# A change to a kernel

A Trainium2 kernel in raw Bass. Each change is traced through the code before it is run; then its result is given, and at the end why.

## The inputs

From the reference program:

~~~python
D_MODEL = 1024
BATCH = 1
SEQ = 128
DEPTH = 2
DEC_BATCH = 1
DEC_SEQ = 512
PAST_LEN = 128
GRID_W = 64
HEAD_DIM = 64
N_HEADS_A = 8
N_KV_A = 2
N_HEADS_B = 8
N_KV_B = 2
A_WIDTH = N_HEADS_A * HEAD_DIM
B_WIDTH = N_HEADS_B * HEAD_DIM
KV_WIDTH_A = N_KV_A * HEAD_DIM
KV_WIDTH_B = N_KV_B * HEAD_DIM
C_WIDTH = 512
C_GROUPS = 4
C_GROUP_DIM = C_WIDTH // C_GROUPS
CHUNK = 128
BLOCK = 128
WINDOW = 128
N_BRANCH = 3
IN_WIDTH = 2 * A_WIDTH + 2 * KV_WIDTH_A + 2 * B_WIDTH + 2 * KV_WIDTH_B + 3 * C_WIDTH
ROPE_BASE = 10000.0
ROPE_FREQS = HEAD_DIM // 4
EPS = 1e-6
NEG_INF = -1e30
DEEPNORM_ALPHA = (2 * DEPTH) ** 0.25
DEEPNORM_BETA = (8 * DEPTH) ** -0.25
kernel_name = 'hybrid_flow_prefix_trunk_step'
_drawn_inputs = setup_inputs
def setup_inputs(seed: int = 0) -> dict:
    key = jax.random.key(seed)
    ks = jax.random.split(key, 32)
    nrm = lambda k, shape, s: jax.random.normal(k, shape, jnp.float32) * s
    D = D_MODEL
    cache_shape = (DEC_BATCH, DEPTH, PAST_LEN, N_KV_A, HEAD_DIM)
    return {
        'x_prompt': nrm(ks[0], (BATCH, SEQ, D), 1.0),
        'x_sample': nrm(ks[1], (DEC_BATCH, DEC_SEQ, D), 1.0),
        'cache_a_k': nrm(ks[2], cache_shape, 1.0),
        'cache_a_v': nrm(ks[3], cache_shape, 1.0),
        'cache_b_k': nrm(ks[4], (DEC_BATCH, DEPTH, PAST_LEN, N_KV_B, HEAD_DIM), 1.0),
        'cache_b_v': nrm(ks[5], (DEC_BATCH, DEPTH, PAST_LEN, N_KV_B, HEAD_DIM), 1.0),
        'c': nrm(ks[6], (DEC_BATCH, D), 1.0),
        'c_ctx': nrm(ks[7], (D,), 1.0),
        'w_mod': nrm(ks[8], (DEPTH, D, 3 * D), D ** -0.5),
        'b_mod': nrm(ks[9], (DEPTH, 3 * D), 0.02),
        'w_in': nrm(ks[10], (DEPTH, D, IN_WIDTH), D ** -0.5),
        'q_norm': 1.0 + nrm(ks[11], (DEPTH, HEAD_DIM), 0.02),
        'k_norm': 1.0 + nrm(ks[12], (DEPTH, HEAD_DIM), 0.02),
        'sink': nrm(ks[13], (DEPTH, N_HEADS_B), 0.5),
        'sgu_g': 1.0 + nrm(ks[14], (DEPTH, C_WIDTH), 0.02),
        'sgu_b': nrm(ks[15], (DEPTH, C_WIDTH), 0.02),
        'w_spatial': nrm(ks[16], (DEPTH, C_GROUPS, CHUNK, CHUNK), CHUNK ** -0.5),
        'b_spatial': nrm(ks[17], (DEPTH, C_GROUPS, CHUNK), 0.02),
        'w_proj_a': nrm(ks[18], (DEPTH, A_WIDTH, D), A_WIDTH ** -0.5 * DEEPNORM_BETA),
        'w_proj_b': nrm(ks[19], (DEPTH, B_WIDTH, D), B_WIDTH ** -0.5 * DEEPNORM_BETA),
        'w_proj_c': nrm(ks[20], (DEPTH, C_WIDTH, D), C_WIDTH ** -0.5 * DEEPNORM_BETA),
        'w_gate': nrm(ks[21], (DEPTH, D, N_BRANCH * D), D ** -0.5),
        'b_gate': nrm(ks[22], (DEPTH, N_BRANCH * D), 0.02),
        'w_out': nrm(ks[23], (DEPTH, D, D), D ** -0.5 * DEEPNORM_BETA),
        'ln_g': 1.0 + nrm(ks[24], (DEPTH, D), 0.02),
        'ln_b': nrm(ks[25], (DEPTH, D), 0.02),
    }
def setup_inputs(seed=0):
    import zlib
    import numpy as np
    out = dict(_drawn_inputs(seed))
    spreads = {}
    factors = {'cache_a_k': 8.0,
     'cache_a_v': 8.0,
     'cache_b_k': 8.0,
     'cache_b_v': 8.0,
     'q_norm': 8.0,
     'k_norm': 9.53,
     'sink': 59.109,
     'sgu_g': 24.467,
     'sgu_b': 24.123,
     'b_spatial': 23.631,
     'b_gate': 8.0}
    for name, (base, spread) in spreads.items():
        noise = np.random.default_rng([zlib.crc32(name.encode()), seed]).standard_normal(out[name].shape)
        drawn = base * np.exp(spread * noise) if base else spread * noise
        out[name] = __import__('jax').numpy.asarray(drawn.astype(out[name].dtype))
    for name, factor in factors.items():
        out[name] = (out[name] * factor).astype(out[name].dtype)
    return out
~~~

## The kernel

This version passes the check below. Parts that the changes do not touch are left out, as marked.

~~~python
from contextlib import ExitStack
import numpy as np
import concourse.bass as bass
from concourse import mybir
P = 128
F32 = mybir.dt.float32
F32R = mybir.dt.float32r
ALU = mybir.AluOpType
ACT = mybir.ActivationFunctionType
AX = mybir.AxisListType
D = 1024
DEPTH = 2
T = 5
LAT = T - 1
TOK = T * P
HALF = TOK // 2
HALF_D = D // 2
HD = 64
NKV = 2
GRP = 4
HEADS = NKV * GRP
KT_D = D // P
BW = 512
KT_B = BW // P
COLS = 256
UK = 4
RAW = 3
RING = 4
EPS = 1e-6
ALPHA = (2 * DEPTH) ** 0.25
NEG = -1e30
CACHE = T
SINK_ROW = 96
UNIT = 1024
BANKS = 8
IN_COLS = {"q_a": 0, "kv_a": 512, "g_a": 768, "q_b": 1280, "kv_b": 1792, "g_b": 2048, "u_c": 2560, "v_c": 3072, "g_c": 3584}
WIDTH = {"q_a": 512, "kv_a": 256, "q_b": 512, "kv_b": 256, "v_c": 512, "out0": 512, "out1": 512}
FIRST_MODS = (0, 4, 1, 5, 2, 6, 3, 7)
def key_slots(br, tile):
    if tile == 0:
        return [(0, None)]
    if br == "a":
        return [(s, None) for s in (1, 2, 3, 4, CACHE)]
    band = [(s, {-1: "before", 0: None, 1: "after"}[s - tile]) for s in (tile - 1, tile, tile + 1) if 1 <= s < T]
    return band + [(CACHE, None)]
def step_slots(br, g):
    if g >= HEADS:
        return [(0, 0, 0)]
    if br == "a":
        return [(s, 1, 4) for s in (CACHE, 1, 2, 3, 4)]
    return [(CACHE, 1, 4)] + [(s, max(1, s - 1), min(4, s + 1)) for s in (1, 2, 3, 4)]
def score_units(br, g):
    if g >= HEADS:
        return ["heads"]
    return [0, 1, 2, 3, "cache"] if br == "a" else [0, 1, 2, 3]
def chunks(stage, n):
    return [("cr", stage[1], stage, i, n) for i in range(n)]
def whole(stage):
    return chunks(stage, 1) + [stage]
SEQUENCE = (0, 1, 2, 3, 8, 4, 5, 6, 7, 9)
def attention(l, br, filler, lag):
    steps = [(g, i) for g in SEQUENCE for i in range(len(step_slots(br, g)))]
    units = {g: [("S", l, br, g, u) for u in range(len(score_units(br, g)))] for g in SEQUENCE}
    out = [*units[0], *units[1], ("row", l, br, 0)]
    filler = list(filler)
    per_step = -(-len(filler) // len(steps)) if filler else 0
    later = []
    def product(n):
        g, i = steps[n]
        out.append(("PV", l, br, g, i))
        if i == len(step_slots(br, g)) - 1:
            out.append(("O", l, br, g))
            if br == "b" and g != SEQUENCE[-1]:
                out.append(("es", l, br, SEQUENCE[SEQUENCE.index(g) + 1]))
            if g >= HEADS or g % 2:
                later.append([2, ("og", l, br, g)])
                later.append([4, ("ol", l, br, g)])
    def tick():
        for item in later:
            item[0] -= 1
        while later and later[0][0] <= 0:
            out.append(later.pop(0)[1])
    for n, (g, i) in enumerate(steps):
        at, count = SEQUENCE.index(g), len(step_slots(br, g))
        out.append(("ST", l, br, g, i))
        if br == "b" and n == 0:
            out.append(("es", l, br, g))
        if i == 0 and at + 1 < len(SEQUENCE):
            out.append(("row", l, br, SEQUENCE[at + 1]))
        if at + 2 < len(SEQUENCE):
            ahead = units[SEQUENCE[at + 2]]
            out.extend(ahead[len(ahead) * i // count:len(ahead) * (i + 1) // count])
        if n >= lag:
            product(n - lag)
        tick()
        out.extend(filler[:per_step])
        del filler[:per_step]
    for n in range(len(steps) - lag, len(steps)):
        product(n)
        tick()
    out.extend(event for _, event in later)
    return out + filler
def spread(main, extra):
    out, n = [], 0
    for i, e in enumerate(main):
        out.append(e)
        want = len(extra) * (i + 1) // len(main)
        out.extend(extra[n:want])
        n = want
    return out
def layer_order(l):
# ... lines 112 to 120 left out
    def mm(name):
        return [("mm", l, name, n) for n in range(KT_D * WIDTH[name] // UNIT)]
    def gate(br, c):
        return ("gT", l, br, c)
    def ins(name):
        return [("in", l, name, t) for t in range(T)]
    out.extend(mm("kv_a"))
    kv = ins("kv_a")
    out.extend(chunks(gate("a", 0), 2)[:1] + kv[0:1] + chunks(gate("a", 0), 2)[1:] + [gate("a", 0)] + kv[1:2])
    q = mm("q_a")
    out.extend([q[0], kv[2], ("kt", l, "a", 0), q[1], ("kt", l, "a", 1), kv[3], q[2], ("kt", l, "a", 2), kv[4], q[3],
                ("kt", l, "a", 3)])
    qs = ins("q_a")
    out.extend([qs[1], *whole(gate("a", 1)), ("kt", l, "a", 4), ("kt", l, "a", CACHE), qs[2], *whole(gate("a", 2)),
                ("qt", l, "a", 1), qs[3], *whole(gate("a", 3)), ("qt", l, "a", 2), qs[4], *whole(("z", l, 0, 0)),
                ("qt", l, "a", 3), qs[0], *whole(("z", l, 0, 1)), ("qt", l, "a", 4), ("qt", l, "a", 0)])
    out.append(("pool", 6, 7))
    filler = []
    for j in range(2, KT_D):
        filler.extend(chunks(("z", l, 0, j), 7))
        filler[-1] = (filler[-1], ("z", l, 0, j))
    out.extend(flat(attention(l, "a", filler, 3)))
    out.append(("pool", 0, 1, 2, 3, 4, 5, 6, 7))
    out.extend(mm("kv_b"))
    kv = ins("kv_b")
    out.extend(("sg", l, j) for j in range(2))
    out.extend([*kv[0:2], *whole(("y", l, 0, 0)), kv[2], *whole(("y", l, 0, 1))])
    out.extend(("sg", l, j) for j in range(2, KT_D))
    q = mm("q_b")
    out.extend([q[0], ("kt", l, "b", 0), ("kt", l, "b", 1), kv[3], q[1], ("kt", l, "b", 2), kv[4], q[2],
                ("kt", l, "b", 3), q[3]])
    qs = ins("q_b")
    out.extend([qs[1], *whole(("y", l, 0, 2)), ("kt", l, "b", 4), ("kt", l, "b", CACHE), qs[2], *whole(("y", l, 0, 3)),
                ("qt", l, "b", 1), qs[3], *whole(("y", l, 0, 4)), ("qt", l, "b", 2), qs[4], *whole(("y", l, 0, 5)),
                ("qt", l, "b", 3), qs[0], *whole(("y", l, 0, 6)), ("qt", l, "b", 4), *whole(("y", l, 0, 7)),
                ("qt", l, "b", 0)])
    for c in range(KT_B):
        out.extend(whole(gate("b", c)))
    out.extend(attention(l, "b", [], 3))
    out.append(("load", l, "late"))
    def gates(r):
        for j in range(0, KT_D, 2):
            mods = {0: [], 1: []}
            if r == 2:
                mods[0] = [("mod", l, 8 + j // 2)]
            if r == 1 and l + 1 < DEPTH:
                mods = {i: [("mod", l + 1, FIRST_MODS[j + i])] for i in range(2)}
            out.extend(whole(("z", l, r, j)))
            out.extend((*m, 0) for m in mods[0])
            if r == 2 and j == 2:
                out.append(("load", l, "x"))
            if r == 2 and j == 6:
                out.extend(whole(("z", l, r, j + 1)))
                out.extend((*m, 1) for m in mods[0])
                out.extend(whole(("y", l, r, j)))
                out.extend(("m", l, i) for i in range(j - 1))
                out.extend(whole(("y", l, r, j + 1)))
            else:
                out.extend(whole(("y", l, r, j)))
                out.extend((*m, 1) for m in mods[0])
                out.extend(whole(("z", l, r, j + 1)))
                out.extend((*m, 0) for m in mods[1])
                out.extend(whole(("y", l, r, j + 1)))
                out.extend((*m, 1) for m in mods[1])
            if r == 2:
                out.append(("bc", l, j // 2))
            out.extend(("col", *m[1:]) for i in range(2) for m in mods[i] if r == 1)
    gates(1)
    out.extend(mm("v_c"))
    vs = ins("v_c")
    for c in range(KT_B):
        out.extend(vs[c:c + 1])
        out.extend(whole(gate("c", c)))
    out.extend([vs[4], ("vn", l)])
    for c in range(KT_B):
        out.extend(whole(gate("u", c)))
    out.extend(("mix", l, g) for g in range(KT_B))
    gates(2)
    if l + 1 < DEPTH:
        out.append(("load", l + 1, "pack"))
    out.extend(("m", l, j) for j in range(KT_D - 3, KT_D))
    out.extend(mm("out0"))
    out.extend(("out", l, half, t) for half in range(2) for t in range(T))
    out.append(("end", l))
    return out
def flat(events):
    for e in events:
        if isinstance(e[0], tuple):
            yield from e
        else:
            yield e
def weight_units(order):
    units, users, freed = [], {}, []
    def add(what, event):
        units.append(what)
        freed.append(event)
        return len(units) - 1
# ... lines 218 to 231 left out
    return units, users, freed
def with_splits(order, freed, lag):
    count, out, started = len(freed), [], False
    due = {n: lag for n in range(RING)}
    turn = 0
# ... lines 237 to 251 left out
    units, users, freed = weight_units(order)
# ... lines 253 to 266 left out
ORDER, LOADS, SPLIT_LOAD, MOD_LOAD, USERS, FREED = complete_order()
def bank_plan():
    place, former, count, holder = {}, {}, [0] * BANKS, [None] * BANKS
    taken, busy = [-1] * BANKS, {}
    free_for_all = set(range(BANKS))
    now, turn = 0, {"S": 0, "ST": 0, "O": 0}
    def take(stage, banks, first=None, until=None):
        if first is None:
            options = [b for b in range(BANKS - banks + 1)
                       if all(b + i in free_for_all and b + i not in busy.values() for i in range(banks))]
            assert options, (stage, busy, now)
            first = min(options, key=lambda b: max(taken[b:b + banks]))
        mine = range(first, first + banks)
        assert not any(b in busy.values() for b in mine), (stage, busy)
        if until is not None:
            for i, b in enumerate(mine):
                busy[(until, i)] = b
        place[stage] = (first, count[first])
        count[first] += 1
        former[stage] = sorted({holder[b] for b in mine} - {None}, key=str)
        for b in mine:
            holder[b] = stage
            taken[b] = now
    for e in ORDER:
        now += 1
        kind = e[0]
        for key in [k for k in busy if k[0] == e]:
            taken[busy.pop(key)] = now
        if kind == "pool":
            free_for_all = set(e[1:])
        elif kind == "mod" and e[3] == 0:
            take(e[:3], 1, until=(*e[:3], 1))
        elif kind in ("col", "bc", "kt", "qt"):
            take(e, 1)
        elif kind in ("h", "mix"):
            take(e, 2)
        elif kind == "cr" and e[3] == 0:
            take(e[2], 2, until=e[2])
        elif kind == "mm" and e[3] == 0:
            for t in range(T):
                stage = ("out", e[1], 0, t) if e[2] == "out0" else ("in", e[1], e[2], t)
                take(stage, 1, until=stage)
        elif kind == "out" and e[2] == 1:
            take(e, 1)
        elif kind in ("S", "row"):
            take(e, 1, turn["S"] % 2)
            turn["S"] += 1
        elif kind == "ST":
            take(e, 1, 2 + turn["ST"] % 2)
            turn["ST"] += 1
        elif kind == "PV" and e[4] == 0:
            stage = ("O",) + e[1:4]
            take(stage, 1, 4 + turn["O"] % 2, until=stage)
            turn["O"] += 1
    return place, former
PLACE, FORMER = bank_plan()
def numbers():
    index, seen = {}, {}
    for e in ORDER:
        kind = e[0]
# ... lines 327 to 336 left out
        index[e] = seen.get(group, 0)
        seen[group] = index[e] + 1
    return index
NO = numbers()
USED_NO = {}
for _e in [e for e in ORDER if e[0] == "mm" and e[3] < KT_D * WIDTH[e[2]] // UNIT - 1]:
    USED_NO[_e] = len(USED_NO) + 1
STAGED_BEFORE_SQ = {}
# ... lines 345 to 350 left out
STEPS = [e for e in ORDER if e[0] == "ST"]
LAST_O = {e[1:3]: e for e in ORDER if e[0] == "O"}
PV_NO = {}
for _e in [e for e in ORDER if e[0] == "PV" and e[4] < len(step_slots(*e[2:4])) - 1]:
    PV_NO[_e] = len(PV_NO) + 1
def k_buffer(t):
    return 0 if t == 0 else 1 + (t - 1) % 2
# ... lines 358 to 377 left out
V_HI, O_DONE, OG_OF, MOD_USER = counts()
ROWS = [e for e in ORDER if e[0] == "row"]
OGS = [e for e in ORDER if e[0] == "og"]
O_STAGES = [e for e in ORDER if e[0] == "O"]
Y_SUMS = [e for e in ORDER if e[0] == "y" and e[2] > 0]
MODS = [e[:3] for e in ORDER if e[0] == "mod" and e[3] == 0]
ES = [e for e in ORDER if e[0] == "es"]
MIXES = [e for e in ORDER if e[0] == "mix"]
PACK = {"b_gate": 3 * KT_D, "norm": 2 * 2 * HD, "sink": HEADS, "cache_k": 2 * NKV * 2 * HD, "cache_v": 2 * P,
        "w_sp": KT_B * P, "b_sp": KT_B * P}
PACK_AT = {}
# ... lines 389 to 392 left out
PACK_SIZE = _at
CONST_SIZE = P + 2 * P + 2 * P + LAT * 2 * HD + 2 * KT_D + DEPTH * 2 * KT_D
def build(nc, a, outs):
    with ExitStack() as ctx:
        def sb(name, shape, dt=F32):
            return ctx.enter_context(nc.sbuf_tensor(name, shape, dt))
        def sem(name):
            return ctx.enter_context(nc.semaphore(name))
# ... lines 401 to 420 left out
        def part(name):
            return pack[:, PACK_AT[name]:PACK_AT[name] + PACK[name]]
# ... lines 423 to 436 left out
        rqk = sb("rqk", [P, 2, HEADS])
        top = sb("top", [P, 3, 2, GRP])
        one_row = sb("one_row", [P, 3, HD], F32R)
        at0 = (nc.sbuf_base + 63) // 64 * 64
        X0, M0, O0, A0 = 0, 20480, 40960, 61440
        ARENA = 53248
        sb("phase_memory", [P, (A0 + ARENA + 64) // 4])
        def at(name, offset, shape, dt=F32):
            size = int(np.prod(shape[1:])) * 4
            assert offset + size <= A0 + ARENA, name
            return nc.alloc_sbuf_tensor_at(name, shape, dt, offset=at0 + offset)
        x = at("x", X0, [P, T, D])
        p_f = at("p_f", X0, [P, 3, BW])
        p_hi = at("p_hi", X0 + 6144, [P, 3, BW], F32R)
        q_m = at("q_m", X0 + 12288, [P, 2, BW], F32R)
        o_inv = at("o_inv", X0 + 16384, [P, BW])
        square = at("square", X0, [P, 2, BW])
        rot_c = at("rot_c", X0 + 4096, [P, BW])
        rot_s = at("rot_s", X0 + 6144, [P, BW])
        q_st = at("q_st", X0 + 8192, [P, 3, BW])
        vn = at("vn", X0, [P, T, BW])
        xn = at("xn", M0, [P, T, D])
        merge = at("merge", M0, [P, KT_D, TOK])
        m_lo = at("m_lo", M0, [P, KT_D, TOK], F32R)
        o_hi = at("o_hi", O0, [P, KT_B, TOK], F32R)
        o_lo = at("o_lo", O0 + 10240, [P, KT_B, TOK], F32R)
        g_t = at("g_t", O0 + 10240, [P, KT_B, TOK])
        hf = at("hf", A0, [P, 2, TOK])
        q_t = at("q_t", A0, [P, HEADS, TOK], F32R)
        k_hi = at("k_hi", A0 + 20480, [P, NKV, TOK + P], F32R)
        k_lo = at("k_lo", A0 + 26624, [P, NKV, TOK + P], F32R)
        vv = at("vv", A0 + 32768, [P, T + 1, 2, 3, HD], F32R)
        p_lo = at("p_lo", A0 + 41984, [P, 3, BW], F32R)
        o_sum = at("o_sum", A0 + 48128, [P, 2, BW])
        sink_row = slice(SINK_ROW, SINK_ROW + 1)
        es, es_hi, es_lo = o_inv[sink_row, :], q_m[sink_row, 0, :], q_m[sink_row, 1, :]
        sgu_g = at("sgu_g", A0, [P, BW])
        sgu_b = at("sgu_b", A0 + 2048, [P, BW])
        c_out = at("c_out", A0 + 4096, [P, 2, TOK])
        m_hi = at("m_hi", A0, [P, KT_D, TOK], F32R)
        gate_bc = at("gate_bc", A0 + 20480, [P, 2, D])
        ln_g_bc = at("ln_g_bc", A0 + 28672, [P, D])
        ln_b_bc = at("ln_b_bc", A0 + 32768, [P, D])
        b_modg_bc = at("b_modg_bc", A0 + 36864, [P, D])
        scaled = at("scaled", A0 + 36864, [P, 2, BW])
        sg = at("sg", A0 + 40960, [P, 2, TOK])
        gy = at("gy", A0 + 46080, [P, 2, TOK])
        x_mid = nc.dram_tensor("x_mid", (T * P, D), F32).ap()
        ps = ctx.enter_context(nc.psum_tensor("ps", [P, BANKS, 512], F32))
        def slot(b, banks=2):
            return ps[:, b:b + banks, :].rearrange("p b n -> p (b n)")
        x_loaded, const_loaded = sem("x_loaded"), sem("const_loaded")
# ... lines 489 to 495 left out
        drained = [sem(f"drained{i}") for i in range(BANKS)]
# ... lines 497 to 501 left out
        es_hi_made, es_lo_made, ones_ready, pv_done = (sem(n) for n in ("es_hi_made", "es_lo_made", "ones_ready", "pv_done"))
# ... lines 503 to 508 left out
        class Tally:
            def __init__(self, step):
                self.step, self.n = step, {}
            def did(self, instruction, semaphore=None):
                s = semaphore or self.step
                instruction.then_inc(s, 1)
                self.n[s.name] = self.n.get(s.name, 0) + 1
                return s, self.n[s.name]
        def wait_filled(eng, stage):
            s, k = PLACE[stage]
            eng.wait_ge(filled[s], k + 1)
            return s
        def wait_drained(eng, stage):
            s, k = PLACE[stage]
            eng.wait_ge(drained[s], k + 1)
        def raw_at(n):
            return n % RAW, 16 * (n // RAW + 1)
        def head_rows(g):
            return slice(HD * (g % 2), HD * (g % 2) + HD)
        def og_part(tile, g):
            return tile[:, g // 2, P:TOK] if g < HEADS else tile[:, 2 * (g - HEADS):2 * (g - HEADS) + 2, 0:P]
        def og_sum(n, g):
            return o_sum[:, n % 2, :] if g < HEADS else o_sum[:, n % 2, 0:2 * P].rearrange("p (c n) -> p c n", c=2)
        def v_blocks(slot_key, kv):
            two = slice(kv, kv + 2)
            return tuple(vv[:, slot_key, n, two, :].rearrange("p s d -> p (s d)") for n in range(2))
        def o_rows(kv):
            return slice(HD * kv, HD * kv + HD)
        with nc.Block() as block:
            @block.sync
            def _(sp):
                splits = 0
                for n in range(len(LOADS)):
                    r, _ = raw_at(n)
                    if n >= RAW:
                        before = LOADS[n - RAW]
                        if before[0] == "mod":
                            if before[3] == 0:
                                sp.wait_ge(mod_half, MODS.index(before[:3]) + 1)
                            else:
                                wait_filled(sp, before[:3])
                        else:
                            splits += 1
# ... lines 552 to 554 left out
                for t in range(T):
                    sp.wait_ge(x_done, T * last + t + 1)
                    dst = outs["y_prompt"][0] if t == 0 else outs["y_sample"][0, (t - 1) * P:t * P, :]
                    sp.dma_start(dst, x[:, t, :]).then_inc(final, 16)
                sp.wait_ge(final, 16 * T)
            @block.tensor
            def _(pe):
                tally = Tally(None)
                did = tally.did
                def begin(stage):
                    for f in FORMER[stage]:
                        wait_drained(pe, f)
                    return PLACE[stage][0]
                def split_product(out, st_hi, st_lo, mv_hi, mv_lo, start, stop):
                    pe.matmul(out, st_hi, mv_hi, start=start, stop=False)
                    pe.matmul(out, st_hi, mv_lo, start=False, stop=False)
                    return pe.matmul(out, st_lo, mv_hi, start=False, stop=stop)
                def tile_product(stage, u, k_first, width, acts, ready):
                    t, b = stage[3], PLACE[stage][0]
                    hi, lo = acts
                    for k in range(UNIT // width):
                        kk = k_first + k
                        if ready is not None:
                            pe.wait_ge(ready, stage[1] * KT_D + kk + 1)
                        cols, tok = slice(k * width, (k + 1) * width), slice(t * P, (t + 1) * P)
                        last = split_product(ps[:, b, 0:width], hi[:, kk, tok], lo[:, kk, tok],
                                             w_hi[:, u % RING, cols], w_lo[:, u % RING, cols], kk == 0, kk == KT_D - 1)
                    return last
# ... lines 583 to 621 left out
                for e in ORDER:
# ... lines 623 to 726 left out
                    elif kind == "ST":
# ... lines 728 to 730 left out
                        s = begin(e)
                        n = NO[("row",) + e[1:4]]
                        if i == 0:
                            wait_drained(pe, ("row",) + e[1:4])
                        key = slice(slot_key * P, (slot_key + 1) * P)
                        if g < HEADS:
                            cols = slice((t0 - 1) * P, t1 * P)
                            q = q_t[:, g, t0 * P:(t1 + 1) * P]
                            masks = [(t, m) for t in range(t0, t1 + 1) for k, m in key_slots(br, t) if k == slot_key and m]
                        else:
                            cols = slice(0, BW)
                            q = q_t[:, kv * GRP:(kv + 1) * GRP, 0:P]
                            masks = []
                        pe.matmul(ps[:, s, cols], k_hi[:, kv, key], q, start=True, stop=False)
                        last = pe.matmul(ps[:, s, cols], k_lo[0:HD + 1, kv, key], q_m[0:HD + 1, n % 2, cols],
                                         start=False, stop=not masks)
                        for t, m in masks:
                            last = pe.matmul(ps[:, s, (t - 1) * P:t * P], ident_r[:, :], mask_r[:, 1 if m == "before" else 0, :],
                                             start=False, stop=(t, m) == masks[-1])
                        did(last, filled[s])
                    elif kind == "PV":
                        _, l, br, g, i = e
                        step = ("ST",) + e[1:]
                        ends = i == len(step_slots(br, g)) - 1
                        slot_key, t0, t1 = step_slots(br, g)[i]
                        kv = g // GRP if g < HEADS else g - HEADS
                        stage = ("O", l, br, g)
                        b = begin(stage) if i == 0 else PLACE[stage][0]
                        cols = slice((t0 - 1) * P, t1 * P) if g < HEADS else slice(0, BW)
                        n = NO[step]
                        high, low = v_blocks(slot_key, kv)
                        pe.wait_ge(p_hi_made, n + 1)
                        pe.matmul(ps[:, b, cols], high, p_hi[:, n % 3, cols], start=i == 0, stop=False)
                        pe.matmul(ps[:, b, cols], low, p_hi[:, n % 3, cols], start=False, stop=False)
                        pe.wait_ge(p_lo_made, n + 1)
                        last = pe.matmul(ps[:, b, cols], high, p_lo[:, n % 3, cols], start=False, stop=ends and br == "a")
                        if ends and br == "b":
                            n = NO[("es", l, br, g)]
                            pe.wait_ge(es_lo_made, n + 1)
                            one = one_row[SINK_ROW:SINK_ROW + 1, kv:kv + 2, :].rearrange("p s d -> p (s d)")
                            pe.matmul(ps[:, b, :], one, es_hi, start=False, stop=False)
                            last = pe.matmul(ps[:, b, :], one, es_lo, start=False, stop=True)
                        did(last, filled[b] if ends else pv_done)
                    elif kind == "mix":
                        _, l, g = e
                        s = begin(e)
                        pe.wait_ge(vn_ready, T * (l + 1))
                        for t in range(T):
                            last = pe.matmul(slot(s)[:, t * P:(t + 1) * P], vn[:, t, g * P:(g + 1) * P], w_sp_t[:, g, :],
                                             start=True, stop=True)
                        did(last, filled[s])
                    elif kind == "out" and e[2] == 1:
                        begin(e)
                        for n, u in enumerate(USERS[("out1", e[1])]):
                            if e[3] == 0:
                                pe.wait_ge(w_ready, u + 1)
# ... lines 787 to 789 left out
            def _(act):
                tally = Tally(act_step)
                did = tally.did
                def load(sm, dst, src):
                    act.dma_start(dst, src).then_inc(sm, 16)
                load(const_loaded, consts[:, :], a["consts"])
                for t in range(T):
# ... lines 797 to 802 left out
                def split_hi(n):
                    r, full = raw_at(SPLIT_LOAD[n])
                    act.wait_ge(raw_full[r], full)
                    if n >= RING:
                        free = FREED[n - RING]
                        if free in USED_NO:
                            act.wait_ge(w_used, USED_NO[free])
                        elif free[0] == "mm":
                            wait_filled(act, ("out", free[1], 0, T - 1) if free[2] == "out0" else ("in", *free[1:3], T - 1))
                        else:
                            wait_filled(act, free)
                    did(act.activation(w_hi[:, n % RING, :], raw[:, r, :], ACT.Copy), hi_made)
                def normalise(l, t):
                    act.wait_ge(nmr_ready, T * l + t + 1)
                    did(act.activation(x[:, t, :], x[:, t, :], ACT.Identity, bias=nmr[:, t:t + 1], scale=rstd[:, t:t + 1]),
                        x_normed)
                for e in ORDER:
# ... lines 820 to 830 left out
                    elif kind == "load" and e[2] == "x":
                        l = e[1]
                        wait_filled(act, ("mix", l, KT_B - 1))
                        if l:
                            act.wait_ge(x_kept, 16 * T)
# ... lines 836 to 891 left out
                    elif kind == "ST":
# ... lines 893 to 895 left out
                        if n >= 3:
# ... lines 897 to 900 left out
                            else:
                                wait_filled(act, ("O",) + product[1:4])
                        _, t0, t1 = step_slots(br, g)[i]
                        cols = slice((t0 - 1) * P, t1 * P) if g < HEADS else slice(0, BW)
                        did(act.activation(p_f[:, n % 3, cols], ps[:, s, cols], ACT.Exp), drained[s])
                        wait_drained(act, e)
                        did(act.activation(p_hi[:, n % 3, cols], p_f[:, n % 3, cols], ACT.Copy), p_hi_made)
                    elif kind == "es":
                        _, l, br, g = e
                        n = NO[e]
                        row = ("row",) + e[1:]
                        wait_drained(act, row)
                        if n:
                            wait_filled(act, ("O",) + ES[n - 1][1:])
                        heads = [(slice(0, BW), g)] if g < HEADS else [(slice(i * P, (i + 1) * P), (g - HEADS) * GRP + i)
                                                                      for i in range(GRP)]
                        for cols, head in heads:
                            tok = did(act.activation(es[:, cols], q_m[HD:HD + 1, NO[row] % 2, cols].bitcast(F32), ACT.Exp,
                                                     bias=sink[SINK_ROW:SINK_ROW + 1, head:head + 1]))
                        act.wait_ge(*tok)
                        did(act.activation(es_hi, es, ACT.Copy), es_hi_made)
                    elif kind == "og":
                        _, l, br, g = e
                        n = NO[e]
                        act.wait_ge(og_ready, n + 1)
                        if (l, br) != (0, "a") and g == 1:
                            wait_filled(act, ("y", l - (br == "a"), 2 if br == "a" else 0, KT_D - 1))
                        did(act.activation(og_part(o_hi, g), og_sum(n, g), ACT.Copy), o_hi_made)
                    elif kind == "gT":
                        _, l, br, c = e
# ... lines 931 to 933 left out
                        if c == 0 and (l or br != "a"):
                            before = {"a": ("y", l - 1, 2, KT_D - 1), "b": ("y", l, 0, KT_D - 1), "c": ("y", l, 1, KT_D - 1)}[br]
                            wait_filled(act, before)
                        did(act.activation(g_t[:, c, :].rearrange("p (b n) -> p b n", b=2), ps[:, s:s + 2, 0:HALF], ACT.Silu),
                            drained[s])
# ... lines 939 to 974 left out
            def _(dve):
# ... lines 976 to 979 left out
                def after(token):
                    dve.wait_ge(*token)
                def ask_rstd(instruction):
                    asked[0] += 1
                    return did(instruction, var_ready)
                def await_rstd():
                    dve.wait_ge(rstd_ready, asked[0])
                def moments(t, halves):
                    for n, src in enumerate(halves):
                        tok = did(dve.bn_stats(bn[:, t, n, :], src))
                    after(tok)
                    return dve.bn_aggr(mv[:, t, :], bn[:, t, 0:len(halves), :])
                def drain(instruction, stage):
                    did(instruction, drained[PLACE[stage][0]])
                    wait_drained(dve, stage)
                def rotate(dst, src, tab, heads, dup, stage):
                    half = HD // 2
                    rc = rot_c[:, 0:heads * HD].rearrange("p (h d) -> p h d", h=heads)
# ... lines 998 to 1069 left out
                def apply_ln_g(l, t):
                    dve.wait_ge(x_normed, T * l + t + 1)
                    did(dve.tensor_tensor(x[:, t, :], x[:, t, :], ln_g_bc[:, :], ALU.mult), x_scaled)
# ... lines 1073 to 1075 left out
                for e in ORDER:
# ... lines 1077 to 1185 left out
                    elif kind == "S":
# ... lines 1187 to 1199 left out
                        if i == len(units) - 1:
                            for earlier in range(len(units)):
                                wait_drained(dve, ("S", l, br, g, earlier))
                            if br == "a" and g < HEADS:
                                did(dve.tensor_tensor(best, best, top[:, c, 1, :], ALU.max), top_ready)
                            elif br == "a":
                                did(dve.tensor_scalar(best, best, 1.0, None, ALU.mult), top_ready)
                            elif g < HEADS:
                                did(dve.tensor_scalar(best, best, sink[:, g:g + 1], None, ALU.max), top_ready)
                            else:
                                did(dve.tensor_tensor(best, best, sink[:, (g - HEADS) * GRP:(g - HEADS + 1) * GRP], ALU.max),
                                    top_ready)
                    elif kind == "row":
                        _, l, br, g = e
                        n = NO[e]
                        s = PLACE[e][0]
                        if g < HEADS:
                            src, dst = q_t[0:HD, g, P:TOK], q_m[0:HD, n % 2, :]
                        else:
                            kv = g - HEADS
                            src = q_t[0:HD, kv * GRP:(kv + 1) * GRP, 0:P]
                            dst = q_m[0:HD, n % 2, :].rearrange("p (h n) -> p h n", h=GRP)
                        if n >= 2:
                            before = ROWS[n - 2]
                            wait_filled(dve, ("ST",) + before[1:] + (len(step_slots(*before[2:])) - 1,))
                            if before[2] == "b":
                                dve.wait_ge(es_hi_made, NO[("es",) + before[1:]] + 1)
                        did(dve.tensor_copy(dst, src))
                        wait_filled(dve, e)
                        did(dve.tensor_scalar(q_m[HD:HD + 1, n % 2, :], ps[0:1, s, :], -1.0, None, ALU.mult), drained[s])
                    elif kind == "es":
                        n = NO[e]
                        dve.wait_ge(es_hi_made, n + 1)
                        did(dve.tensor_tensor(es_lo, es, es_hi, ALU.subtract), es_lo_made)
                    elif kind == "O":
                        _, l, br, g = e
                        b = wait_filled(dve, e)
                        n = NO[OG_OF[e]]
                        if n >= 2:
                            dve.wait_ge(o_done, O_DONE[("ol",) + OGS[n - 2][1:]])
                        kv = g // GRP if g < HEADS else g - HEADS
                        mine, sums = o_rows(kv), o_rows(1 - kv)
                        if NO[e]:
                            wait_drained(dve, O_STAGES[NO[e] - 1])
                        after(did(dve.reciprocal(o_inv[0:HD, :], ps[sums, b, :])))
                        if g < HEADS:
                            did(dve.tensor_tensor(o_sum[head_rows(g), n % 2, :], ps[mine, b, :], o_inv[0:HD, :], ALU.mult),
                                drained[b])
                        else:
                            for odd in range(2):
# ... lines 1250 to 1254 left out
                    elif kind == "gT" and e[2] == "u":
                        _, l, _, c = e
                        s = wait_filled(dve, e)
                        if c == 0:
                            wait_drained(dve, ("gT", l, "c", KT_B - 1))
                        g2 = g_t[:, c, :].rearrange("p (b n) -> p b n", b=2)
                        did(dve.tensor_tensor(g2, ps[:, s:s + 2, 0:HALF], g2, ALU.mult), drained[s])
# ... lines 1262 to 1314 left out
            def _(pool):
# ... lines 1316 to 1318 left out
                def root(out, src, eps):
                    asked[0] += 1
                    pool.wait_ge(var_ready, asked[0])
                    n = out.shape[-1]
                    pool.wait_ge(*did(pool.tensor_scalar(with_eps[:, 0:n], src, eps, None, ALU.add)))
                    did(pool.tensor_tensor(out, with_eps[:, 0:n], minus_half[:, 0:n], ALU.pow), rstd_ready)
                def add_ln_b(l, t):
                    pool.wait_ge(x_scaled, T * l + t + 1)
                    did(pool.tensor_tensor(x[:, t, :], x[:, t, :], ln_b_bc[:, :], ALU.add), x_done)
# ... lines 1328 to 1387 left out
_OUTS = {"y_prompt": (1, P, D), "y_sample": (1, 4 * P, D), "state_a_k": (1, DEPTH, P, NKV, HD),
         "state_a_v": (1, DEPTH, P, NKV, HD), "state_b_k": (1, DEPTH, P, NKV, HD), "state_b_v": (1, DEPTH, P, NKV, HD)}
PLAIN = ("x_prompt", "x_sample", "b_mod", "sgu_g", "sgu_b", "ln_g", "ln_b")
def rope_constants():
    grid_w, freqs, n = 64, HD // 4, 4 * P
    row = np.repeat(np.arange(n // grid_w, dtype=np.float32), grid_w)
    col = np.tile(np.arange(grid_w, dtype=np.float32), n // grid_w)
    inv = np.power(np.float32(10000.0), -np.arange(freqs, dtype=np.float32) / np.float32(freqs))
    ang = np.concatenate([row[:, None] * inv, col[:, None] * inv], axis=-1)
    c, s = np.cos(ang), np.sin(ang)
    both = np.stack([np.concatenate([c, c], -1), np.concatenate([-s, s], -1)], axis=1)
    return np.ascontiguousarray(both.reshape(4, P, 2, HD).transpose(1, 0, 2, 3)).astype(np.float32)
def k_tiles(w):
    return w.reshape(-1, P, w.shape[-1]).transpose(1, 0, 2)
# ... lines 1402 to 1432 left out
    def over_partitions(v):
        return np.broadcast_to(v.reshape(1, -1), (P, v.size))
# ... lines 1435 to 1459 left out
def kernel(**inputs):
# ... lines 1461 to 1468 left out
    for name, v in laid.items():
        v = np.ascontiguousarray(v)
        arrays[f"in_{name}"] = v
        args[name] = nc.dram_tensor(f"in_{name}", v.shape, mybir.dt.from_np(v.dtype), kind="ExternalInput").ap()
    for name, shape in _OUTS.items():
        outs[name] = nc.dram_tensor(name, shape, F32, kind="ExternalOutput").ap()
    build(nc, args, outs)
    r = _run(nc, [arrays], core_ids=[0])
    return tuple(r.results[0][name] for name in _OUTS)
~~~

## The check

Each version is built for the chip and then run in the instruction-level simulator with its race detector on. The run must end, and the outputs must be finite and agree with the reference within bounds. A version can fail by a data race, a semaphore race, a deadlock, NaN or inf, wrong values, a read of memory that it has not written, or a refusal by the build. The simulator fills memory that was never written with NaN and refuses most reads of bytes that still belong to an earlier tile. The race detector takes semaphore waits and drains, with what follows from them, as order. Queue order serves between TensorE's matmuls and transposes, except in the row-tile case below; on another engine it does not order a compute instruction's write after an earlier compute instruction's read, whatever the distance. It also counts as data races, when nothing orders them, two engines on one PSUM bank and 32-partition quadrant, reads included; two matmuls from different row tiles of one tiling mode into one bank and quadrant; and two Pool instructions in which different Q7 cores both read or both write the same 16 partitions, the cores being counted from each operand's start partition. A wait on an engine's compute instruction covers its earlier compute instructions. Most reads of SBUF or PSUM bytes last written under another tensor's name are refused, padding included.

## Change 1, to the kernel above

~~~diff
--- before.py
+++ after.py
@@ -58,46 +58,55 @@
 def whole(stage):
     return chunks(stage, 1) + [stage]
 SEQUENCE = (0, 1, 2, 3, 8, 4, 5, 6, 7, 9)
-def attention(l, br, filler, lag):
+def attention(l, br, filler, lag, row_ahead, score_ahead):
     steps = [(g, i) for g in SEQUENCE for i in range(len(step_slots(br, g)))]
-    units = {g: [("S", l, br, g, u) for u in range(len(score_units(br, g)))] for g in SEQUENCE}
-    out = [*units[0], *units[1], ("row", l, br, 0)]
+    first = {g: steps.index((g, 0)) for g in SEQUENCE}
+    early = {n: [] for n in range(-1, len(steps))}
+    start = -1
+    for g in SEQUENCE:
+        units = [("S", l, br, g, u) for u in range(len(score_units(br, g)))]
+        end = max(first[g] - score_ahead, -1)
+        for i, e in enumerate(units):
+            early[start + (end - start) * (i + 1) // len(units)].append(e)
+        early[max(first[g] - row_ahead, -1)].append(("row", l, br, g))
+        start = end
+    for n in early:
+        early[n].sort(key=lambda e: (e[0] == "S", SEQUENCE.index(e[3])) if n >= 0 else (SEQUENCE.index(e[3]), e[0] == "row"))
     filler = list(filler)
     per_step = -(-len(filler) // len(steps)) if filler else 0
-    later = []
+    out, later = list(early[-1]), []
+    if br == "b":
+        out.extend(("es", l, br, g) for g in SEQUENCE[:1])
     def product(n):
         g, i = steps[n]
         out.append(("PV", l, br, g, i))
         if i == len(step_slots(br, g)) - 1:
-            out.append(("O", l, br, g))
-            if br == "b" and g != SEQUENCE[-1]:
-                out.append(("es", l, br, SEQUENCE[SEQUENCE.index(g) + 1]))
+            at = SEQUENCE.index(g)
+            later.append([1, ("O", l, br, g)])
+            if br == "b" and at + 2 < len(SEQUENCE):
+                later.append([1, ("es", l, br, SEQUENCE[at + 2])])
             if g >= HEADS or g % 2:
-                later.append([2, ("og", l, br, g)])
-                later.append([4, ("ol", l, br, g)])
+                later.append([3, ("og", l, br, g)])
+                later.append([5, ("ol", l, br, g)])
     def tick():
         for item in later:
             item[0] -= 1
-        while later and later[0][0] <= 0:
-            out.append(later.pop(0)[1])
+        for item in [i for i in later if i[0] <= 0]:
+            out.append(item[1])
+            later.remove(item)
     for n, (g, i) in enumerate(steps):
-        at, count = SEQUENCE.index(g), len(step_slots(br, g))
         out.append(("ST", l, br, g, i))
-        if br == "b" and n == 0:
-            out.append(("es", l, br, g))
-        if i == 0 and at + 1 < len(SEQUENCE):
-            out.append(("row", l, br, SEQUENCE[at + 1]))
-        if at + 2 < len(SEQUENCE):
-            ahead = units[SEQUENCE[at + 2]]
-            out.extend(ahead[len(ahead) * i // count:len(ahead) * (i + 1) // count])
+        out.extend(early[n])
+        if br == "b" and n == first[SEQUENCE[1]] - row_ahead:
+            out.append(("es", l, br, SEQUENCE[1]))
+        tick()
         if n >= lag:
             product(n - lag)
-        tick()
         out.extend(filler[:per_step])
         del filler[:per_step]
     for n in range(len(steps) - lag, len(steps)):
+        tick()
         product(n)
-        tick()
     out.extend(event for _, event in later)
     return out + filler
 def spread(main, extra):
@@ -139,7 +148,7 @@
     for j in range(2, KT_D):
         filler.extend(chunks(("z", l, 0, j), 7))
         filler[-1] = (filler[-1], ("z", l, 0, j))
-    out.extend(flat(attention(l, "a", filler, 3)))
+    out.extend(flat(attention(l, "a", filler, 3, 2, 4)))
     out.append(("pool", 0, 1, 2, 3, 4, 5, 6, 7))
     out.extend(mm("kv_b"))
     kv = ins("kv_b")
@@ -156,16 +165,19 @@
                 ("qt", l, "b", 0)])
     for c in range(KT_B):
         out.extend(whole(gate("b", c)))
-    out.extend(attention(l, "b", [], 3))
+    out.extend(attention(l, "b", [], 3, 2, 4))
     out.append(("load", l, "late"))
     def gates(r):
         for j in range(0, KT_D, 2):
+            mix = [("mix", l, KT_B - 1)] if (r, j) == (2, 0) else []
             mods = {0: [], 1: []}
             if r == 2:
                 mods[0] = [("mod", l, 8 + j // 2)]
             if r == 1 and l + 1 < DEPTH:
                 mods = {i: [("mod", l + 1, FIRST_MODS[j + i])] for i in range(2)}
-            out.extend(whole(("z", l, r, j)))
+            out.extend(whole(("z", l, r, j)) + mix)
+            if mix:
+                out.extend(whole(("z", l, r, 1)))
             out.extend((*m, 0) for m in mods[0])
             if r == 2 and j == 2:
                 out.append(("load", l, "x"))
@@ -178,7 +190,8 @@
             else:
                 out.extend(whole(("y", l, r, j)))
                 out.extend((*m, 1) for m in mods[0])
-                out.extend(whole(("z", l, r, j + 1)))
+                if not mix:
+                    out.extend(whole(("z", l, r, j + 1)))
                 out.extend((*m, 0) for m in mods[1])
                 out.extend(whole(("y", l, r, j + 1)))
                 out.extend((*m, 1) for m in mods[1])
@@ -187,14 +200,12 @@
             out.extend(("col", *m[1:]) for i in range(2) for m in mods[i] if r == 1)
     gates(1)
     out.extend(mm("v_c"))
-    vs = ins("v_c")
+    out.extend([*ins("v_c"), ("vn", l)])
     for c in range(KT_B):
-        out.extend(vs[c:c + 1])
         out.extend(whole(gate("c", c)))
-    out.extend([vs[4], ("vn", l)])
     for c in range(KT_B):
         out.extend(whole(gate("u", c)))
-    out.extend(("mix", l, g) for g in range(KT_B))
+        out.extend(("mix", l, c - 1) for _ in range(c > 0))
     gates(2)
     if l + 1 < DEPTH:
         out.append(("load", l + 1, "pack"))
@@ -275,7 +286,7 @@
             options = [b for b in range(BANKS - banks + 1)
                        if all(b + i in free_for_all and b + i not in busy.values() for i in range(banks))]
             assert options, (stage, busy, now)
-            first = min(options, key=lambda b: max(taken[b:b + banks]))
+            first = min(options, key=lambda b: (b % banks, max(taken[b:b + banks])))
         mine = range(first, first + banks)
         assert not any(b in busy.values() for b in mine), (stage, busy)
         if until is not None:
@@ -309,7 +320,7 @@
         elif kind == "out" and e[2] == 1:
             take(e, 1)
         elif kind in ("S", "row"):
-            take(e, 1, turn["S"] % 2)
+            take(e, 1, (0, 1, 6, 7)[turn["S"] % (2 if e[2] == "a" else 4)])
             turn["S"] += 1
         elif kind == "ST":
             take(e, 1, 2 + turn["ST"] % 2)
@@ -448,8 +459,8 @@
         x = at("x", X0, [P, T, D])
         p_f = at("p_f", X0, [P, 3, BW])
         p_hi = at("p_hi", X0 + 6144, [P, 3, BW], F32R)
-        q_m = at("q_m", X0 + 12288, [P, 2, BW], F32R)
-        o_inv = at("o_inv", X0 + 16384, [P, BW])
+        q_m = at("q_m", X0 + 12288, [P, 3, BW], F32R)
+        o_inv = at("o_inv", X0 + 18432, [P, BW])
         square = at("square", X0, [P, 2, BW])
         rot_c = at("rot_c", X0 + 4096, [P, BW])
         rot_s = at("rot_s", X0 + 6144, [P, BW])
@@ -469,7 +480,9 @@
         p_lo = at("p_lo", A0 + 41984, [P, 3, BW], F32R)
         o_sum = at("o_sum", A0 + 48128, [P, 2, BW])
         sink_row = slice(SINK_ROW, SINK_ROW + 1)
-        es, es_hi, es_lo = o_inv[sink_row, :], q_m[sink_row, 0, :], q_m[sink_row, 1, :]
+        es = o_inv[sink_row, :]
+        es_halves = [(q_m[sink_row, 0, :], q_m[sink_row, 1, :])]
+        es_halves.append(tuple(k_lo[sink_row, v, 0:BW] for v in range(NKV)))
         sgu_g = at("sgu_g", A0, [P, BW])
         sgu_b = at("sgu_b", A0 + 2048, [P, BW])
         c_out = at("c_out", A0 + 4096, [P, 2, TOK])
@@ -742,7 +755,7 @@
                             q = q_t[:, kv * GRP:(kv + 1) * GRP, 0:P]
                             masks = []
                         pe.matmul(ps[:, s, cols], k_hi[:, kv, key], q, start=True, stop=False)
-                        last = pe.matmul(ps[:, s, cols], k_lo[0:HD + 1, kv, key], q_m[0:HD + 1, n % 2, cols],
+                        last = pe.matmul(ps[:, s, cols], k_lo[0:HD + 1, kv, key], q_m[0:HD + 1, n % 3, cols],
                                          start=False, stop=not masks)
                         for t, m in masks:
                             last = pe.matmul(ps[:, s, (t - 1) * P:t * P], ident_r[:, :], mask_r[:, 1 if m == "before" else 0, :],
@@ -768,6 +781,7 @@
                             n = NO[("es", l, br, g)]
                             pe.wait_ge(es_lo_made, n + 1)
                             one = one_row[SINK_ROW:SINK_ROW + 1, kv:kv + 2, :].rearrange("p s d -> p (s d)")
+                            es_hi, es_lo = es_halves[n % 2]
                             pe.matmul(ps[:, b, :], one, es_hi, start=False, stop=False)
                             last = pe.matmul(ps[:, b, :], one, es_lo, start=False, stop=True)
                         did(last, filled[b] if ends else pv_done)
@@ -911,14 +925,16 @@
                         row = ("row",) + e[1:]
                         wait_drained(act, row)
                         if n:
-                            wait_filled(act, ("O",) + ES[n - 1][1:])
+                            act.wait_ge(es_lo_made, n)
+                        if n >= 2:
+                            wait_filled(act, ("O",) + ES[n - 2][1:])
                         heads = [(slice(0, BW), g)] if g < HEADS else [(slice(i * P, (i + 1) * P), (g - HEADS) * GRP + i)
                                                                       for i in range(GRP)]
                         for cols, head in heads:
-                            tok = did(act.activation(es[:, cols], q_m[HD:HD + 1, NO[row] % 2, cols].bitcast(F32), ACT.Exp,
+                            tok = did(act.activation(es[:, cols], q_m[HD:HD + 1, NO[row] % 3, cols].bitcast(F32), ACT.Exp,
                                                      bias=sink[SINK_ROW:SINK_ROW + 1, head:head + 1]))
                         act.wait_ge(*tok)
-                        did(act.activation(es_hi, es, ACT.Copy), es_hi_made)
+                        did(act.activation(es_halves[n % 2][0], es, ACT.Copy), es_hi_made)
                     elif kind == "og":
                         _, l, br, g = e
                         n = NO[e]
@@ -1214,22 +1230,23 @@
                         n = NO[e]
                         s = PLACE[e][0]
                         if g < HEADS:
-                            src, dst = q_t[0:HD, g, P:TOK], q_m[0:HD, n % 2, :]
+                            src, dst = q_t[0:HD, g, P:TOK], q_m[0:HD, n % 3, :]
                         else:
                             kv = g - HEADS
                             src = q_t[0:HD, kv * GRP:(kv + 1) * GRP, 0:P]
-                            dst = q_m[0:HD, n % 2, :].rearrange("p (h n) -> p h n", h=GRP)
-                        if n >= 2:
-                            before = ROWS[n - 2]
+                            dst = q_m[0:HD, n % 3, :].rearrange("p (h n) -> p h n", h=GRP)
+                        if n >= 3:
+                            before = ROWS[n - 3]
                             wait_filled(dve, ("ST",) + before[1:] + (len(step_slots(*before[2:])) - 1,))
                             if before[2] == "b":
                                 dve.wait_ge(es_hi_made, NO[("es",) + before[1:]] + 1)
                         did(dve.tensor_copy(dst, src))
                         wait_filled(dve, e)
-                        did(dve.tensor_scalar(q_m[HD:HD + 1, n % 2, :], ps[0:1, s, :], -1.0, None, ALU.mult), drained[s])
+                        did(dve.tensor_scalar(q_m[HD:HD + 1, n % 3, :], ps[0:1, s, :], -1.0, None, ALU.mult), drained[s])
                     elif kind == "es":
                         n = NO[e]
                         dve.wait_ge(es_hi_made, n + 1)
+                        es_hi, es_lo = es_halves[n % 2]
                         did(dve.tensor_tensor(es_lo, es, es_hi, ALU.subtract), es_lo_made)
                     elif kind == "O":
                         _, l, br, g = e
~~~

### Trace

1. The hunks in order.
- `attention` takes `row_ahead, score_ahead`. S units and rows are placed through `early`, `O` and `es` are deferred by one tick, and `es` is issued two groups ahead.
- Both calls pass 3, 2, 4.
- `gates(2)` places mix 3 after z(2,0), and z(2,1) before y(2,0).
- The v_c section runs all `in` events and `vn` first, then gates c, then gates u with mix c-1 between.
- `bank_plan`: two-bank stages prefer an even first bank. S/row in branch b use banks 0, 1, 6, 7.
- `q_m` has 3 slots at X0+12288, and `o_inv` moves to X0+18432.
- `es_halves`: even n in q_m row 96, odd n in k_lo row 96.
- ST, PV, es and row index `% 3`, `es_halves[n % 2]` and `ROWS[n - 3]`.

2. Space. q_m takes 3*2048 = 6144 bytes, 12288 to 18432. o_inv takes 2048, ending at 20480 = M0. k_lo holds 768 columns per kv, so `0:BW` is inside each block. No allocation total grows. All operands stay on partition 96, as `one_row` does, so the DVE subtract has both inputs in one quadrant.

3. Schedule by hand. Every headed group has 5 steps in both branches, groups 8 and 9 have one, 42 in all. `first` is 0, 5, 10, 15, 20 (g8), 21 (g4), 26, 31, 36, 41 (g9). Group 0 has start = end = -1, so its units and row 0 fall in `early[-1]`. Group 1 has end 1 and row at 3. Group 8: S ends at 16, row at 18. Group 4: S all at 17, row at 19. Group 9: S ends at 37, row at 39. Each row follows its own S units, and rows keep SEQUENCE order.

4. es order. es 0 follows `early[-1]`, which has row 0. es 1 is at n = 5-2 = 3, after `early[3]` with row 1. For g8: g2 ends with the product of step 14 in trip 17, so the tick of 18 emits es 8, after row 8 in `early[18]`. For g4: product 19 in trip 22, es at 23, row at 19. For g5: product 20 in trip 23, es at 24, row 24 just before. For g9: es at 39, row at 39 before it. `wait_drained(act, row)` therefore always looks backwards.

5. es buffers. Can ACT overwrite `es` while DVE still subtracts? `act.wait_ge(es_lo_made, n)` covers es n-1, and that DVE step itself waited for `es_hi_made`, so ACT's own earlier read is covered too. Can half n%2 be overwritten while PE reads it? `wait_filled(act, ("O",) + ES[n - 2][1:])` closes that. DVE's es_lo write follows through es_hi_made.

6. q_m slots. Row n waits for the last ST of `ROWS[n - 3]` and, in branch b, for the es that reads row 64. Row index 5 (g4) at step 19 looks to g2, whose last ST is step 14. Index 8 at step 34 needs es of index 5, issued at 23. Rows 0:65 and row 96 do not overlap, so es_hi or es_lo does not touch the score operand.

7. Rows run on globally if n does so, as `ROWS[n - 3]` indexes them: the phases begin at slots 0, 1, 2, 0. Slot 0 shares 12288 to 14336 with q_st's third buffer. In the first phase its last holder is now the final row, index 9. Does the next q_st write meet the final ST? q_st also shares bytes with p_hi, which the last PVs read, so the handover must follow the last PV, which is issued after that ST. The line is left out.

8. es 0 now precedes ST 0 on ACT and writes q_m row 96. The q_st bytes under it were read by PE transposes. Row 0 was filled by PE after those transposes, DVE waited for that, and es waits for row 0 drained. The chain orders it.

9. k_lo row 96. ST reads `k_lo[0:HD + 1...]` only, so es does not disturb it. Write and read use one tensor name. The last odd es lies in k_lo until O of g9. ln_g_bc, at A0+28672, overlaps k_lo's second block, and ln_b_bc in the same region overlaps vv, which the last PV reads. The `late` load's wait is left out; waiting for the last O would cover the new bytes. Whether a helper fills k_lo rows above 64 is left out as well.

10. Forward waits. ACT's ST n seems to wait for PV n-3, which PE issues after `early[n]`. Can PE be stuck there? Its S and row stages need DVE drains in `early[n]`. DVE meets these before the tick's O and es, so DVE's wait on ACT's es comes later. At 24: PE's PV(4,0) needs O3 drained, which DVE reaches in tick 23 ahead of es 4. es 4 needs ACT past ST 23, hence PV 20, whose own es was made from tick 18. No cycle. If DVE waited on ACT at ST, the former step 20 (row 4 and all S units of g5 on two banks) would already have blocked, so that edge is not in play.

11. O banks. O3 is popped from `busy` at tick 23 and PV(4,0) takes its bank at 24. O8 is popped at 24 and PV(5,0) takes it at 29. At the tail, tick emits O7 before PV(9), whose bank was O6's. The asserts hold.

12. og/ol. Group 3 gives og at 25 and ol at 27, group 8 gives og at 26 and ol at 28, so the order becomes og3, og8, ol3, ol8. Does this break the two o_sum slots? O8 (index 2) waits for ol of index 0, and O4 (index 3) for ol3, emitted at 27 before O4 at 29. og and ol keep the same relative numbering.

13. S banks 6, 7 in branch b: no filler runs there, O uses 4, 5 and ST 2, 3. `begin` waits for FORMER holders, two-bank gates included. A stage's semaphore belongs to its first bank, and the next holder of that bank waits for its drain, so drains from ACT and DVE on one semaphore stay in order. The even preference only orders the legal options.

14. mix. mix g uses g_t[:, g], filled by gT u g; mix c-1 comes after gT u c. o_lo shares g_t's bytes chunk by chunk: the write for g lands on chunk g, already multiplied, while gT u writes chunk c. vn is complete: `vn` comes before the gates, and PE waits `vn_ready`. `load x` waits for mix 3, now at j = 0, ahead of j = 2. z(2,0) and z(2,1) both before y(2,0) occupy two sg slots, as j = 6 already does.

15. DVE's mix branch is left out. A wait there on the last gT u would block DVE on its own later work; a per-chunk wait would not. No printed line shows the former. The weight order is recomputed from the order by `complete_order`, also partly left out.

16. Weighing. No printed line gives a race, cycle or bad bytes. The riskiest new access is the odd es half in k_lo row 96, closed by the wait on `ES[n - 2]` and by ST's `0:HD + 1` limit. The remaining risk is in the unprinted mix wait and handovers, where a hang would be the likeliest form. The forecast is a pass.

Verdict before the run: it passes the check (chance of passing: 76 in 100).

### Result

The version passed the check. It also gave the right result on a Trainium2 chip.

## Why change 1 passed

A near version deadlocked:

~~~text
DeadlockException: Deadlock detected!
simulate(): machine quiescent with 24 timeline(s) still parked — deadlock:
  core 0 I-11683: parked on SemWait { wait: SyncWait { sync_type: semaphore, id: 132, ant_name: Some("drained6"), wait_mode: sem_ge_imm, wait_value: Some(20), wait_reg: None }, receive_overhead_ns: 4 }
  core 0 I-14083: parked on SemWait { wait: SyncWait { sync_type: semaphore, id: 148, ant_name: Some("es_hi_made"), wait_mode: sem_ge_imm, wait_value: Some(2), wait_reg: None }, receive_overhead_ns: 7 }
[cut]
~~~

From that version to this one:

~~~diff
--- before.py
+++ after.py
@@ -97,7 +97,7 @@
     for n, (g, i) in enumerate(steps):
         out.append(("ST", l, br, g, i))
-        if br == "b" and n == 2:
+        out.extend(early[n])
+        if br == "b" and n == first[SEQUENCE[1]] - row_ahead:
             out.append(("es", l, br, SEQUENCE[1]))
-        out.extend(early[n])
         tick()
         if n >= lag:
~~~

The easiest break is branch b's second sink event. `es` for group 1 is safe only after that group's `row`. ACT starts it with `wait_drained(act, row)`, while DVE, which performs that drain, meets `es` with `dve.wait_ge(es_hi_made, n + 1)`.

Each compute engine walks the same `ORDER`. Group 1's first step is 5 and `row_ahead` is 2, so its row sits in `early[3]`. This version emits `early[n]` first and tests `n == first[SEQUENCE[1]] - row_ahead`, so `es` also falls at trip 3, behind the row.

The near version used `n == 2`, ahead of `early[n]`. ACT then waited for a row that DVE could reach only after passing `es`, and DVE waited for ACT's second `es_hi_made`.

The message fits. By the printed code, branch a takes 52 S/row turns, so branch b starts at position 0 of `(0, 1, 6, 7)`. Row 1 is the eleventh take and gets bank 6, matching `drained6`. The DVE wait is `es_hi_made` at value 2, which is n = 1. The engines of the two instruction ids are likely ACT and DVE; the message does not name them. The deciding rule comes from the code: an event's wait must not precede, on the producing engine, the event that satisfies it, where that engine would itself block first on work behind that wait.

The trace in hindsight. The forecast was right. Step 4 decided it: `es` 1 at 3, "after `early[3]` with row 1", and it checked the later groups too.

Step 3 is false in "Group 4: S all at 17". With start 16 and end 17, only the last unit lands at 17; four in branch a and three in branch b land at 16.

Step 16 called the odd half in `k_lo` the riskiest; the near run points to the placement in step 4.

Steps 7, 9 and 15 rested partly on left-out lines: the `q_st` handover, the `late` load and DVE's mix event. The pass settles these for the check, and the chip run gave the right result.

To carry over. When a shared event order feeds several in-order engine streams and an event is moved earlier, compute the trip and the position within the trip of both it and the event it waits for. Check whether the engine that must satisfy the wait would itself block at the moved event first.
